# A change to a kernel

A Trainium2 kernel in Tile. Each change is traced through the code before it is run; then its result is given, and at the end why.

## The inputs

From the reference program:

~~~python
D_MODEL = 1024
BATCH = 1
SEQ = 1024
DEPTH = 2
N_HEADS = 16
N_KV_HEADS = 4
HEAD_DIM = 64
GROUP = N_HEADS // N_KV_HEADS
ATTN_WIDTH = N_HEADS * HEAD_DIM
KV_WIDTH = N_KV_HEADS * HEAD_DIM
WINDOW = 128
BLOCK = 128
ATTN_IN = 2 * ATTN_WIDTH + 2 * KV_WIDTH
POOL_WIDTH = D_MODEL
POOL_WINDOWS = (2, 4, 8, 16)
N_POOL_GROUPS = len(POOL_WINDOWS)
POOL_GC = POOL_WIDTH // N_POOL_GROUPS
POOL_IN = 2 * POOL_WIDTH
N_MIXERS = 2
N_A = (DEPTH + 1) // 2
N_B = DEPTH // 2
EPS = 1e-6
DEPTH_2 = 1
GRID_W = 64
N_META = 16
NA_HEADS = 8
NA_HEAD_DIM = 64
NA_WIDTH = NA_HEADS * NA_HEAD_DIM
NA_WIN_H = 8
NA_WIN_W = 16
HG_HEADS = 4
HG_DK = 128
HG_DV = 128
HG_KDIM = HG_HEADS * HG_DK
HG_VDIM = HG_HEADS * HG_DV
HG_CHUNK = 16
D_FF = 4 * D_MODEL
IN_SPLIT = (NA_WIDTH, NA_WIDTH, NA_WIDTH,
            HG_KDIM, HG_KDIM, HG_KDIM, HG_VDIM, HG_VDIM,
            D_MODEL, D_MODEL)
IN_COLS = sum(IN_SPLIT)
_drawn_inputs = setup_inputs
def setup_inputs(seed=0):
    out = dict(first_inputs(seed))
    for name, value in second_inputs(seed + 1).items():
        if name != "x":
            out[name + "_2"] = value
    return out
def setup_inputs(seed=0):
    import zlib
    import numpy as np
    out = dict(_drawn_inputs(seed))
    spreads = {}
    factors = {'attn_sinks': 8.0, 'hg_norm_2': 3.246, 'na_rpb_2': 8.0, 'hg_lb_logits_2': 3.477}
    for name, (base, spread) in spreads.items():
        noise = np.random.default_rng([zlib.crc32(name.encode()), seed]).standard_normal(out[name].shape)
        drawn = base * np.exp(spread * noise) if base else spread * noise
        out[name] = __import__('jax').numpy.asarray(drawn.astype(out[name].dtype))
    for name, factor in factors.items():
        out[name] = (out[name] * factor).astype(out[name].dtype)
    return out
~~~

## The kernel

This version passes the check below. Parts that the changes do not touch are left out, as marked.

~~~python
from contextlib import ExitStack
import concourse.bass as bass
import concourse.tile as tile
from concourse import mybir
from concourse.masks import make_identity
from concourse._compat import with_exitstack
F32 = mybir.dt.float32
F32R = mybir.dt.float32r
BF16 = mybir.dt.bfloat16
U8 = mybir.dt.uint8
I32 = mybir.dt.int32
AF = mybir.ActivationFunctionType
ALU = mybir.AluOpType
AX = mybir.AxisListType
PSUM = bass.MemoryType.PSUM
P = 128
T = 1024
D = 1024
NT = T // P
KT = D // P
# ... lines 21 to 24 left out
def fused_kernel(tc, a, out, stop=None, dbg=None):
    nc = tc.nc
    ctx = ExitStack()
    def f(x):
        return x.bitcast(F32)
# ... lines 30 to 32 left out
    const = ctx.enter_context(tc.tile_pool(name="const", bufs=1))
    small = ctx.enter_context(tc.tile_pool(name="small", bufs=6))
    wpool = ctx.enter_context(tc.tile_pool(name="wpool", bufs=3))
    xt = ctx.enter_context(tc.tile_pool(name="xt", bufs=1))
    ident = const.tile([P, P], F32, name="ident")
# ... lines 38 to 41 left out
    def load_w(*parts):
        raw = wpool.tile([P, 1024], F32, name="wraw", bufs=3)
        for view, src in parts:
            nc.sync.dma_start(out=view(raw), in_=src)
        return raw
# ... lines 47 to 66 left out
    def w_cols(w, c0):
        raw = load_w(cols(w, c0))
        return split_w(raw.rearrange("p (k c) -> p k c", k=KT), [KT, P])
    def w_rows(w, r0, nk, c0, nc_):
        per = 1024 // nc_
        outs = []
        for i in range(0, nk, per):
            n = min(per, nk - i)
            ra = r0 + i * P
            raw = load_w((lambda r: r[:, :n * nc_].rearrange("p (k c) -> p k c", k=n),
                          w[ra:ra + n * P, c0:c0 + nc_].rearrange("(k p) c -> p k c", p=P)))
            h, l = split_w(raw[:, :n * nc_].rearrange("p (k c) -> p k c", k=n), [n, nc_])
            outs += [(h[:, j, :], l[:, j, :]) for j in range(n)]
        return outs
    def mm3(ps, terms, first=True, last=True, chain=False):
# ... lines 82 to 88 left out
    def pair(hi, lo, *idx):
        return hi[idx], lo[idx]
    def split_evac(hi, lo, src, lo_eng=None):
        nc.scalar.copy(out=hi, in_=src)
        (lo_eng or nc.vector).tensor_tensor(out=lo, in0=src, in1=f(hi), op=ALU.subtract)
# ... lines 94 to 106 left out
    def rsqrt(ss, n, rows=P):
        hx, r, w_ = small3(ss.shape[-1])
        nc.vector.tensor_scalar(out=hx[:rows], in0=ss[:rows], scalar1=0.5 / n, scalar2=0.5 * EPS, op0=ALU.mult,
                                op1=ALU.add)
        newton(hx[:rows], r[:rows], w_[:rows])
        return r
    def rnorm(src, n, pool, tag="junk", rows=P, **kw):
        junk = pool.tile([P, 1024], BF16, name=tag, **kw)
        ss = small.tile([P, 1], F32, name="ss")
# ... lines 116 to 121 left out
        def at(self, k, sl):
            i = int(sl.start >= self.cut)
            assert i or sl.stop <= self.cut
            if i not in self.h:
                self.h[i] = xt.tile([P, KT, 512 if i else 528], F32R, name=f"xh{i}")
                self.l[i] = xt.tile([P, KT, 512 if i else 528], F32R, name=f"xl{i}")
            v = slice(sl.start - i * self.cut, sl.stop - i * self.cut)
            return self.h[i][:, k, v], self.l[i][:, k, v]
    def transposed(alloc, xn, gcol, xx, t0, off=0):
        n = len(xn) * P
        for k in range(KT):
            ps = alloc(k)[:, :n]
            for i, x_ in enumerate(xn):
                nc.tensor.transpose(ps[:, i * P:(i + 1) * P], x_[:, k * P:(k + 1) * P], ident)
            h, l = xx.at(k, slice(off + t0 * P, off + t0 * P + n))
            nc.scalar.activation(out=h, in_=ps, func=AF.Copy, scale=gcol[:, k:k + 1])
            nc.vector.scalar_tensor_tensor(out=l, in0=ps, scalar=gcol[:, k:k + 1], in1=f(h), op0=ALU.mult,
                                           op1=ALU.subtract)
# ... lines 140 to 143 left out
    def pieces_fm(ps_pool, xx, w, evac, cs=slice(0, T), cut=1):
# ... lines 145 to 157 left out
    def proj_fm(ps_pool, w, xx, evac, cs=slice(0, T)):
        run(pieces_fm(ps_pool, xx, lambda: w, evac, cs))
    def run(calls):
        for c_ in calls:
# ... lines 162 to 173 left out
    g_mix, g_mlp = vecs[:, 24:32], vecs[:, 32:40]
    rfin = const.tile([P, NT], F32, name="rfin")
# ... lines 176 to 179 left out
    def norm_into_xt(gcol, alloc, pool, xtag="xn", xbufs=5):
        xx = XT()
        def norms(half):
            xn = []
            for i, n in ((0, 4),) if half == 0 else ((0, 2), (2, 2)):
                ss = small.tile([P, n], F32, name="nm" if n == 2 else "ss4")
                for j in range(n):
                    junk = pool.tile([P, 1024], BF16, name="junk", bufs=1)
                    nc.scalar.activation(out=junk, in_=X[:, half * 4 + i + j, :], func=AF.Square,
                                         accum_out=ss[:, j:j + 1])
                r = rsqrt(ss, D)
                for j in range(n):
                    xr = pool.tile([P, D], F32, name=xtag, bufs=xbufs)
                    if j % 2:
                        nc.scalar.activation(out=xr, in_=X[:, half * 4 + i + j, :], func=AF.Copy, scale=r[:, j:j + 1])
                    else:
                        nc.vector.tensor_scalar_mul(xr, X[:, half * 4 + i + j, :], r[:, j:j + 1])
                    xn.append(xr)
            return xn
        def do(half, xn=None):
# ... lines 200 to 214 left out
        raw = load_w(*parts)
# ... lines 216 to 218 left out
        ps = ps_pool.tile([P, 512], F32, name="mm")
# ... lines 220 to 222 left out
    with lay:
        with ExitStack() as ph:
            kv = ph.enter_context(tc.tile_pool(name="kv", bufs=1))
            qp = ph.enter_context(tc.tile_pool(name="qp", bufs=2))
            sp = ph.enter_context(tc.tile_pool(name="sp", bufs=3))
            SB = 3
            psm = ph.enter_context(tc.tile_pool(name="psm", bufs=6 - SB, space=PSUM))
# ... lines 230 to 266 left out
                ssq = small.tile([P, n], F32, name="nm" if n == 2 else "ss4")
# ... lines 268 to 334 left out
                nm = small.tile([P, 2], F32, name="nm")
                rs = small.tile([P, 2], F32, name="rs")
# ... lines 337 to 360 left out
                ph_ = sp.tile([P, 2, 2, P], F32R, name="ph", bufs=2)
# ... lines 362 to 409 left out
        xpool = xp.enter_context(tc.tile_pool(name="xpool", bufs=1, side="right"))
        X = xpool.tile([P, NT, D], F32, name="X")
        up2 = xp.enter_context(tc.tile_pool(name="up2", bufs=1, side="right"))
        pst = xp.enter_context(tc.tile_pool(name="pst", bufs=4, space=PSUM))
        psm = xp.enter_context(tc.tile_pool(name="psm", bufs=4, space=PSUM))
# ... lines 415 to 423 left out
        xx, norms, norm_half = norm_into_xt(g_pool, lambda k: pst.tile([P, 512], F32, name="tp"), up2, "pp", 6)
        for kp in range(4):
# ... lines 426 to 429 left out
            for ch, t in ([(ch, t) for ch in range(2) for t in range(NT)] if kp < 3 else
# ... lines 431 to 435 left out
                if kp == 3 and (ch, t) == (1, 5):
                    xn = norms(0)
# ... lines 438 to 443 left out
    def add_out(ps_pool, terms, ws_by_ch, hook=None, scale=None, tiles=range(NT), half=None, by_ch=False):
        for t, ch in [(t, ch) for ch in range(2) for t in tiles] if by_ch else [(t, ch) for t in tiles for ch in range(2)]:
            csl = slice(ch * 512, ch * 512 + 512)
            ps = ps_pool.tile([P, 512], F32, name="mm")
            mm3(ps, list(zip(terms(t), ws_by_ch[ch])))
            if scale is None:
                nc.vector.tensor_tensor(out=X[:, t, csl], in0=X[:, t, csl], in1=ps, op=ALU.add)
            else:
                nc.vector.scalar_tensor_tensor(out=X[:, t, csl], in0=X[:, t, csl], scalar=scale[:, t:t + 1],
                                               in1=ps, op0=ALU.mult, op1=ALU.add)
            if half:
                half(t, ch)
            if hook and ch:
                hook(t)
    w2 = a["w_in_2"][0]
    dram = ctx.enter_context(tc.tile_pool(name="dram", bufs=1, space=bass.MemoryType.DRAM))
    d_h = dram.tile([NT, P, D], F32, name="d_h")
# ... lines 461 to 465 left out
    def bcast(pool, src, name):
        t_ = pool.tile([P, D], F32, name=name)
        nc.gpsimd.dma_start(out=t_, in_=src.partition_broadcast(P))
        return t_
    TOK = slice(NM, NM + T)
    MTOK = [slice(0, 264), slice(264, 528), slice(528, TM)]
    def gate(ps_pool, pool, g, cut=1, bufs=2, name="gate", w=None):
        def ev(ps, sl):
            st = pool.tile([P, T if name == "z" else 512], F32, name=name, bufs=bufs)[:, :512]
# ... lines 475 to 478 left out
    with ExitStack() as ph:
        pm = ph.enter_context(tc.tile_pool(name="pm", bufs=2))
        pn = ph.enter_context(tc.tile_pool(name="pn", bufs=1))
        up = ph.enter_context(tc.tile_pool(name="up", bufs=2))
# ... lines 483 to 496 left out
        for dst, src in ((4, 0), (0, 120), (124, 124)):
# ... lines 498 to 507 left out
        for g in range(4):
# ... lines 509 to 520 left out
            for j in range(2):
# ... lines 522 to 524 left out
                while step < win:
                    nxt = up.tile([P, 16 + T], F32, name="sum")
# ... lines 527 to 542 left out
            def mixed(hfs):
                for j in range(2):
                    w = w_cols(w_pin, 1024 + (2 * g + j) * P)
                    for hf in hfs:
                        proj_fm(psm, w, xx, lambda ps, sl: nc.scalar.activation(
                            out=zs[j][:, sl], in_=ps, func=AF.Silu), slice(hf * 512, hf * 512 + 512))
                wm = w_rows(w_mix[g], 0, 2, 0, 256)
                for j in range(2):
                    for hf in hfs:
                        sl = slice(hf * 512, hf * 512 + 512)
                        ps = psm.tile([P, 512], F32, name="mm")
                        mm3(ps, [((wm[k][0][:, j * P:(j + 1) * P], wm[k][1][:, j * P:(j + 1) * P]),
                                  (pp[k][0][:, sl], pp[k][1][:, sl])) for k in range(2)])
                        nc.vector.scalar_tensor_tensor(
                            out=zs[j][:, sl], in0=ps, scalar=c_scale[:, 2 * g + j:2 * g + j + 1], in1=zs[j][:, sl],
                            op0=ALU.mult, op1=ALU.mult)
                        split_evac(ms[j][0][:, sl], ms[j][1][:, sl], zs[j][:, sl])
                return [w_rows(w_pout, 2 * g * P, 2, ch * 512, 512) for ch in range(2)]
            def terms(t):
                return [(m[0][:, t * P:(t + 1) * P], m[1][:, t * P:(t + 1) * P]) for m in ms]
# ... lines 563 to 566 left out
        xn, sums, last = {}, {}, []
        def square(j, t):
            junk = up.tile([P, 1024], BF16, name="sum")
# ... lines 570 to 574 left out
        def group(t0, n):
            ss = [small.tile([P, n], F32, name="nm" if n == 2 else "ss4") for _ in range(2)]
# ... lines 577 to 579 left out
            def hook(t):
# ... lines 581 to 596 left out
                r2 = r[:, n:]
# ... lines 598 to 607 left out
        add_out(psm, terms, mixed((0,)), group(0, 4), tiles=range(4))
        wo = mixed((1,))
# ... lines 610 to 612 left out
        add_out(psm, terms, wo, group(4, 4), tiles=range(4, NT))
# ... lines 614 to 623 left out
    xx = x2
    with ExitStack() as ph:
        kp = ph.enter_context(tc.tile_pool(name="kp", bufs=1))
        pc = ph.enter_context(tc.tile_pool(name="pc", bufs=1))
        sp = ph.enter_context(tc.tile_pool(name="sp", bufs=4))
        bp = ph.enter_context(tc.tile_pool(name="bp", bufs=2))
        qp = ph.enter_context(tc.tile_pool(name="qp", bufs=2))
        psm = ph.enter_context(tc.tile_pool(name="psm", bufs=2, space=PSUM))
        pst = ph.enter_context(tc.tile_pool(name="pst", bufs=2, space=PSUM))
# ... lines 633 to 718 left out
        def na_scores(u, a_, bs):
# ... lines 720 to 727 left out
            ss = []
            for j in range(2):
                s = sp.tile([P, 400], F32, name="s")
                mx = small.tile([P, 1], F32, name="mx")
                rs = small.tile([P, 1], F32, name="rs1")
# ... lines 733 to 739 left out
        def na_transposes(u, a_, ss):
            vh, vl = u["v"]
            terms = []
# ... lines 743 to 747 left out
                p_h = sp.tile([P, 2, 2, P], F32R, name="ph")
# ... lines 749 to 783 left out
        ss, tm_ = {}, {}
# ... lines 785 to 813 left out
    if stop == "na":
        with tc.tile_pool(name="dbg", bufs=1) as dp:
            tt = dp.tile([P, 4, T], F32, name="tt")
# ... lines 817 to 820 left out
    with ExitStack() as ph:
        pc = ph.enter_context(tc.tile_pool(name="pc", bufs=1))
        gp = ph.enter_context(tc.tile_pool(name="gp", bufs=2))
        psm = ph.enter_context(tc.tile_pool(name="psm", bufs=2, space=PSUM))
        psa = ph.enter_context(tc.tile_pool(name="psa", bufs=4, space=PSUM))
        pst = ph.enter_context(tc.tile_pool(name="pst", bufs=2, space=PSUM))
        H, GB = 512, 4
# ... lines 828 to 830 left out
        xs_ = pc.tile([P, P], I32, name="xs_")
        nc.gpsimd.iota(xr_, pattern=[[1, P]], base=0, channel_multiplier=0)
        nc.gpsimd.iota(xs_, pattern=[[0, P]], base=0, channel_multiplier=1)
# ... lines 834 to 861 left out
        def forget(ps, F, K, d, hh):
            nc.scalar.activation(out=F, in_=ps, func=AF.Sigmoid)
            nc.scalar.activation(out=K, in_=ps, func=AF.Sigmoid, scale=-1.0)
            lo_, hi_ = lb[:, d, 0, hh:hh + 1], lb[:, d, 1, hh:hh + 1]
# ... lines 866 to 873 left out
        class Head:
            def __init__(self, hh):
                self.hh, self.t = hh, {}
            def tile(self, name, hf, shape=None, bufs=2):
                if (name, hf) not in self.t:
                    self.t[name, hf] = gp.tile(shape or [P, 2, H], F32, name=name, bufs=bufs)
                return self.t[name, hf]
# ... lines 881 to 903 left out
            def meta_state(self):
                n, ft, Km = 1, self.t["Fm", 0], self.t["Km", 0]
                while n < NM:
# ... lines 907 to 910 left out
                    if nb > 1:
                        nf = gp.tile([P, nb], F32, name=f"fm{nb}")
# ... lines 913 to 938 left out
            def level(self, l, hf):
                K, Q, A, tcur = [self.t[x_, hf] for x_ in ("K", "Q", "A", "tot")]
# ... lines 941 to 950 left out
                nc.vector.tensor_tensor(out=kp_, in0=kp_, in1=tot(tcur, ns, False, nb, n), op=ALU.mult)
                nc.vector.tensor_tensor(out=qp_, in0=qp_, in1=tot(tcur, ns, True, nb, n), op=ALU.mult)
                nxt = self.t["tot", hf] = gp.tile([P, 2, nb], F32, name=f"t{l}")
                tv = tcur.rearrange("p d (b h) -> p d b h", h=2)
                nc.vector.tensor_tensor(out=nxt, in0=tv[:, :, :, 0], in1=tv[:, :, :, 1], op=ALU.mult)
            def states(self, d, hf):
                K, tcur, Sf, Sb = self.t["K", hf], self.t["tot", hf], self.Sf, self.Sb
                tp = pst.tile([P, 512], F32, name="tp")
                for ch in range(4):
                    nc.tensor.transpose(tp[:, ch * P:(ch + 1) * P], K[:, d, ch * P:(ch + 1) * P], ident)
# ... lines 961 to 966 left out
                for ch in (range(4) if d == 0 else range(3, -1, -1)):
                    c, kv_ = hf * 4 + ch, kvp[:, ch * P:(ch + 1) * P]
                    if d == 0 and c + 1 < NT:
                        nc.vector.scalar_tensor_tensor(
                            out=Sf[:, c + 1, :], in0=Sf[:, c, :], scalar=tcur[:, 0, ch:ch + 1], in1=kv_,
                            op0=ALU.mult, op1=ALU.add)
                    elif d == 1 and c == NT - 1:
                        nc.vector.tensor_copy(out=Sb[:, c - 1, :], in_=kv_)
                    elif d == 1 and c > 0:
                        nc.vector.scalar_tensor_tensor(
                            out=Sb[:, c - 1, :], in0=Sb[:, c, :], scalar=tcur[:, 1, ch:ch + 1], in1=kv_,
                            op0=ALU.mult, op1=ALU.add)
            def output(self, hf):
# ... lines 980 to 982 left out
                for ch in range(4):
# ... lines 984 to 986 left out
                    nc.tensor.matmul(ops[:, csl], lhsT=Q[:, 1, csl], rhs=self.Sf[:, c, :], start=False,
                                     stop=(c == NT - 1))
                    if c < NT - 1:
                        nc.tensor.matmul(ops[:, csl], lhsT=Q[:, 0, csl], rhs=self.Sb[:, c, :], start=False, stop=True)
                ss = small.tile([P, 4], F32, name="ss4")
                sq = gp.tile([P, P], BF16, name="sq", bufs=1)
                for ch in range(4):
                    nc.scalar.activation(out=sq, in_=ops[:, ch * P:(ch + 1) * P], func=AF.Square,
                                         accum_out=ss[:, ch:ch + 1])
                r = rsqrt(ss, P)
                y = gp.tile([P, H], F32, name="kt")
                nc.vector.tensor_tensor(out=y.rearrange("p (c v) -> p c v", c=4),
                                        in0=ops.rearrange("p (c v) -> p c v", c=4),
                                        in1=r.unsqueeze(2).broadcast_to([P, 4, P]), op=ALU.mult)
                self.t["y", hf] = y
            def finish(self, hf):
                hh, y = self.hh, self.t["y", hf]
                tp = pst.tile([P, 512], F32, name="tp")
                for ch in range(4):
                    nc.tensor.transpose(tp[:, ch * P:(ch + 1) * P], y[:, ch * P:(ch + 1) * P], ident)
                sl = slice(hf * H, hf * H + H)
                oh_ = gp.tile([P, H], F32, name="oh")
                nc.vector.scalar_tensor_tensor(out=oh_, in0=tp, scalar=gn[:, hh:hh + 1], in1=self.t["gs", 0][:, sl],
                                               op0=ALU.mult, op1=ALU.mult)
                if hh < 3:
                    nc.sync.dma_start(out=d_hg[hh][:, sl], in_=oh_)
                else:
                    split_evac(*oo.at(7, sl), oh_)
            def scan(self):
                st = [self.meta_state] + [lambda hf=hf: self.begin(hf) for hf in range(2)]
                st += [lambda l=l, hf=hf: self.level(l, hf) for l in range(7) for hf in range(2)]
                st += [lambda d=d, hf=hf: self.states(d, hf) for d, hf in ((0, 0), (1, 1), (0, 1), (1, 0))]
                return st + [lambda: self.output(0), lambda: self.output(1)]
            def ends(self):
                return [lambda: self.finish(0), lambda: self.finish(1)]
        def weave(steps, fill):
            done = 0
            for i, st in enumerate(steps):
                st()
# ... lines 1026 to 1028 left out
        w_na, w_hg, w_o = a["w_na_out_2"][0], a["w_hg_out_2"][0], a["w_o_2"][0]
        def pair_cols(w, d_):
            raw = load_w(*[(lambda r, i=i: r[:, i * 512:(i + 1) * 512].rearrange("p (k c) -> p k c", k=4),
                            w[:, (d_ + i) * P:(d_ + i + 1) * P].rearrange("(k p) c -> p k c", p=P)) for i in range(2)])
            h, l = split_w(raw.rearrange("p (k c) -> p k c", k=KT), [KT, P])
            return [[(h[:, 4 * i + k, :], l[:, 4 * i + k, :]) for k in range(4)] for i in range(2)]
        wn = {}
        def y_na(d_, hf):
            if d_ not in wn:
                wn[d_], wn[d_ + 1] = pair_cols(w_na, d_)
            sl = slice(hf * 512, hf * 512 + 512)
            st = gp.tile([P, 512], F32, name="gate", bufs=GB)
            nc.sync.dma_start(out=st, in_=d_gate[d_][:, sl])
            ps = psm.tile([P, 512], F32, name="mm")
            mm3(ps, [(wn[d_][k], oo.at(k, sl)) for k in range(4)])
            nc.vector.scalar_tensor_tensor(out=st, in0=st, scalar=1.0, in1=ps, op0=ALU.add, op1=ALU.mult)
            nc.sync.dma_start(out=d_y[d_][:, sl], in_=st)
        def load_o(hf, src):
            sl = slice(hf * 512, hf * 512 + 512)
            for j in range(0, len(src), 2):
                pr = src[j:j + 2]
                raw = load_w(*[(lambda r, n=n: r[:, n * 512:(n + 1) * 512], d_[:, sl]) for n, (i, d_) in enumerate(pr)])
                for n, (i, d_) in enumerate(pr):
                    split_evac(*oo.at(i, sl), raw[:, n * 512:(n + 1) * 512])
        head = Head(0)
        run(head.projections())
        gates = [p_ for g in range(8, 16) for p_ in gate(psm, gp, g, 2, GB)]
        last = []
        for hh in range(3):
            nxt = Head(hh + 1)
            n = (10, 9, 9)[hh]
            fill = gates[:4] + head.out_gate() + nxt.projections() + gates[4:n]
            gates = gates[n:]
            st = head.scan()
            weave(st[:5] + last + st[5:], fill)
            last = head.ends()
            head = nxt
        oo = XT()
        og, ona_, ohg = head.out_gate(), [(i, d_na[i]) for i in range(4)], [(4 + i, d_hg[i]) for i in range(3)]
        fill = gates[:2] + og[:2] + [lambda: load_o(0, ona_)] + gates[2:] + og[2:] + [lambda: load_o(1, ona_)]
        fill += [lambda d_=d_ + i, hf=hf: y_na(d_, hf) for d_ in range(0, 8, 2) for hf in range(2) for i in range(2)]
        fill.insert(18, lambda: load_o(0, ohg))
        fill.insert(20, lambda: load_o(1, ohg))
        st = head.scan()
        weave(st[:3] + last + st[3:-1], fill[:-4])
        for c_ in (fill[-4], st[-1], fill[-3], *head.ends(), fill[-2], fill[-1]):
            c_()
    if stop == "hg":
        with tc.tile_pool(name="dbg", bufs=1) as dp:
            tt = dp.tile([P, 4, T], F32, name="tt")
            nc.sync.dma_start(out=tt, in_=d_hg.rearrange("c p t -> p c t"))
            dump("ohg", tt)
        ctx.close()
        return
# ... lines 1083 to 1112 stand in the diff
            mx, wh = [], pair_cols(w_hg, e)
            for i in range(2):
                m_h = gp.tile([P, T], F32R, name="mh", bufs=4)
                m_l = gp.tile([P, T], F32R, name="ml", bufs=4)
                mx.append((m_h, m_l))
                for hf in range(2):
                    sl = slice(hf * 512, hf * 512 + 512)
                    sg = []
                    for src in (d_gate[8 + e + i], d_y[e + i]):
                        g_ = gp.tile([P, 512], F32, name="sg", bufs=8)
                        nc.sync.dma_start(out=g_, in_=src[:, sl])
                        sg.append(g_)
                    ps = bank()
                    mm3(ps, [(wh[i][k], oo.at(4 + k, sl)) for k in range(4)])
                    nc.vector.tensor_tensor(out=sg[0], in0=ps, in1=sg[0], op=ALU.mult)
                    nc.vector.scalar_tensor_tensor(out=sg[0], in0=sg[1], scalar=0.5, in1=sg[0], op0=ALU.mult,
# ... lines 1129 to 1152 stand in the diff
        nc.scalar.copy(out=c_, in_=ps)
        return c_
    def add_bank(c_, ps):
        nc.vector.tensor_tensor(out=c_, in0=c_, in1=ps, op=ALU.add)
        return c_
    with ExitStack() as ph:
        xs = ph.enter_context(tc.tile_pool(name="xs", bufs=1, reuse_waits="tile"))
        sh = {i: [xs.tile([P, 4, 512], F32R, name=f"s{i}{n}") for n in "hl"] for i in (2, 3, 4)}
        act = {"A11": lambda k: xx.at(k, H0), "A12": lambda k: xx.at(4 + k, H0), "A22": lambda k: xx.at(4 + k, H1),
               "S1": lambda k: xx.at(k, H1)}
        for i in (2, 3, 4):
# ... lines 1164 to 1217 stand in the diff
            hv, lv = [t_[:, :n * P].rearrange("p (k c) -> p k c", k=n) for t_ in (hi, lo)]
# ... lines 1219 to 1262 stand in the diff
                fin[t] = st.tile([P, 2], F32, name="fin", bufs=NT)
            ss, csl = fin[t], slice(ch * 512, ch * 512 + 512)
            junk = st.tile([P, 1024], BF16, name="junk", bufs=1)
            nc.scalar.activation(out=junk[:, csl], in_=X[:, t, csl], func=AF.Square, accum_out=ss[:, ch:ch + 1])
            if (t, ch) != (NT - 1, 0):
                nc.gpsimd.tensor_tensor(out=X[:, t, csl], in0=X[:, t, csl], in1=nf[:, csl], op=ALU.mult)
        def finish(t):
            ss, tsl = fin[t], slice(t * P, (t + 1) * P)
            nc.vector.tensor_tensor(out=ss[:, :1], in0=ss[:, :1], in1=ss[:, 1:], op=ALU.add)
            r = rsqrt(ss[:, :1], D)
            if t < NT - 1:
                nc.scalar.activation(out=X[:, t, :], in_=X[:, t, :], func=AF.Copy, scale=r)
                nc.sync.dma_start(out=out[tsl, :], in_=X[:, t, :])
            else:
                nc.vector.scalar_tensor_tensor(out=X[:, t, :512], in0=X[:, t, :512], scalar=r, in1=nf[:, :512],
                                               op0=ALU.mult, op1=ALU.mult)
# ... lines 1279 to 1308 stand in the diff
            for i in range(2):
                hi = wpool.tile([P, 1024], F32R, name="whi").rearrange("p (k c) -> p k c", k=2)
                lo = wpool.tile([P, 1024], F32R, name="wlo").rearrange("p (k c) -> p k c", k=2)
                split_evac(hi, lo, b_[i], nc.gpsimd)
                res.append((hi, lo))
            return res
        def times(banks, s_, w_, first):
            for i in range(2):
                for t in range(4):
# ... lines 1318 to 1324 stand in the diff
                    dst = X[:, 4 * h + t, ch * 512:ch * 512 + 512]
                    nc.vector.tensor_tensor(out=dst, in0=dst, in1=banks[t], op=ALU.add)
                    if done and c == NCH - 1:
# ... lines 1328 to 1369 stand in the diff
        "w_down_2", "norm_mix_2", "norm_mlp_2", "norm_final_2", "hg_norm_2", "na_rpb_2", "hg_lb_logits_2"]
def kernel(**inputs):
    import numpy as _np
    import concourse.bacc as _bacc
    import concourse.tile as _tile
    from concourse.bass_utils import run_bass_kernel_spmd as _run
    nc = _bacc.Bacc("TRN2", target_bir_lowering=False, num_devices=1)
    arrays, args = {}, {}
    for name in _INS:
        v = _np.ascontiguousarray(inputs[name])
        arrays[f"in_{name}_dram"] = v
        args[name] = nc.dram_tensor(f"in_{name}_dram", v.shape, mybir.dt.from_np(v.dtype), kind="ExternalInput").ap()
    out = nc.dram_tensor("out_0_dram", (1, T, D), F32, kind="ExternalOutput").ap()
    with _tile.TileContext(nc) as tc:
        fused_kernel(tc, args, out[0])
    r = _run(nc, [arrays], core_ids=[0])
    return r.results[0]["out_0_dram"]
~~~

## The check

Each version is built for the chip and then run in the instruction-level simulator with its race detector on. The run must end, and the outputs must be finite and agree with the reference within bounds. A version can fail by a data race, a semaphore race, a deadlock, NaN or inf, wrong values, a read of memory that it has not written, or a refusal by the build. The simulator fills memory that was never written with NaN and refuses most reads of bytes that still belong to an earlier tile. Tile gives a tile its slot at its first write; tiles of one tag take their slots in the order in which the code first writes them, while other ready work may be reordered; a deadlock over slots is found when the kernel is built. The race detector takes semaphore waits and drains, with what follows from them, as order. Queue order serves between TensorE's matmuls and transposes, except in the row-tile case below; on another engine it does not order a compute instruction's write after an earlier compute instruction's read, whatever the distance. It also counts as data races, when nothing orders them, two engines on one PSUM bank and 32-partition quadrant, reads included; two matmuls from different row tiles of one tiling mode into one bank and quadrant; and two Pool instructions in which different Q7 cores both read or both write the same 16 partitions, the cores being counted from each operand's start partition. A wait on an engine's compute instruction covers its earlier compute instructions. Most reads of SBUF or PSUM bytes last written under another tensor's name are refused, padding included.

## Change 1, to the kernel above

~~~diff
--- before.py
+++ after.py
@@ -1083,30 +1083,36 @@
     w_up, w_dn = a["w_up_2"][0], a["w_down_2"][0]
     NPR = w_up.shape[1] // (2 * P)
     d_x = dram.tile([NT, P, D], F32, name="d_x")
-    d_u = dram.tile([2, 2, NPR, P, 512], F32, name="d_u")
+    d_u = {n: dram.tile([P, NPR, 512], F32, name=f"d_{n}") for n in ("A11", "A12", "A22", "S1", "S2", "S3", "S4")}
+    x0p = ctx.enter_context(tc.tile_pool(name="x0p", bufs=1))
     st = ctx.enter_context(tc.tile_pool(name="st", bufs=1, side="right", reuse_waits="tile"))
-    xs_ = ExitStack()
-    ctx.callback(xs_.close)
-    X = xs_.enter_context(tc.tile_pool(name="xpool2", bufs=1, side="right")).tile([P, NT, D], F32, name="X2")
+    x1_ = ExitStack()
+    ctx.callback(x1_.close)
+    x1p = x1_.enter_context(tc.tile_pool(name="x1p", bufs=1, side="right"))
+    xa, xb = x0p.tile([P, 4, D], F32, name="Xa"), x1p.tile([P, 4, D], F32, name="Xb")
+    class Halves:
+        def __getitem__(self, i):
+            return (xb if i[1] >= 4 else xa)[i[0], i[1] % 4, i[2]]
+    X = Halves()
+    ALL = slice(0, P)
     psm = ctx.enter_context(tc.tile_pool(name="psm", bufs=8, space=PSUM))
     xx = XT()
     def bank():
         return psm.tile([P, 512], F32, name="mm")
     def stage():
-        return st.tile([P, 512], F32, name="st", bufs=8)
-    def norms(half):
-        for i, n in ((0, 4),) if half == 0 else ((0, 2), (2, 2)):
-            ss = small.tile([P, n], F32, name="nm" if n == 2 else "ss4")
-            xn = [X[:, half * 4 + i + j, :] for j in range(n)]
-            for j in range(n):
-                junk = st.tile([P, 1024], BF16, name="junk", bufs=1)
-                nc.scalar.activation(out=junk, in_=xn[j], func=AF.Square, accum_out=ss[:, j:j + 1])
-            r = rsqrt(ss, D)
-            for j in range(n):
-                if j % 2:
-                    nc.scalar.activation(out=xn[j], in_=xn[j], func=AF.Copy, scale=r[:, j:j + 1])
-                else:
-                    nc.vector.tensor_scalar_mul(xn[j], xn[j], r[:, j:j + 1])
+        return st.tile([P, 512], F32, name="st", bufs=10)
+    def norms(t0, n):
+        ss = small.tile([P, n], F32, name="nm" if n == 2 else "ss4")
+        xn = [X[ALL, t0 + j, slice(0, D)] for j in range(n)]
+        for j in range(n):
+            junk = st.tile([P, 1024], BF16, name="junk", bufs=1)
+            nc.scalar.activation(out=junk, in_=xn[j], func=AF.Square, accum_out=ss[:, j:j + 1])
+        r = rsqrt(ss, D)
+        for j in range(n):
+            if j % 2:
+                nc.scalar.activation(out=xn[j], in_=xn[j], func=AF.Copy, scale=r[:, j:j + 1])
+            else:
+                nc.vector.tensor_scalar_mul(xn[j], xn[j], r[:, j:j + 1])
     with ExitStack() as ph:
         gp = ph.enter_context(tc.tile_pool(name="gp", bufs=2))
         def mixed(e):
@@ -1129,24 +1135,31 @@
                                                    op1=ALU.add)
                     split_evac(m_h[:, sl], m_l[:, sl], sg[0])
             return mx
+        def terms(mx):
+            return lambda t: [(m[0][:, t * P:(t + 1) * P], m[1][:, t * P:(t + 1) * P]) for m in mx]
+        def wo(e):
+            return [w_rows(w_o, e * P, 2, ch * 512, 512) for ch in range(2)]
         def last_hook(t):
-            nc.sync.dma_start(out=d_x[t], in_=X[:, t, :])
+            nc.sync.dma_start(out=d_x[t], in_=X[ALL, t, slice(0, D)])
             if t == 5:
-                norms(0)
+                norms(0, 4)
             if t == 6:
-                transposed(lambda k: bank(), [X[:, i, :] for i in range(4)], g_mlp, xx, 0)
-        mx = mixed(0)
-        for e in range(0, KT, 2):
-            nxt = mixed(e + 2) if e < KT - 2 else None
-            if e == 0:
-                for t in range(NT):
-                    nc.sync.dma_start(out=X[:, t, :], in_=d_h[t])
-            wo = [w_rows(w_o, e * P, 2, ch * 512, 512) for ch in range(2)]
-            if e == KT - 2:
+                transposed(lambda k: bank(), [X[ALL, i, slice(0, D)] for i in range(4)], g_mlp, xx, 0)
+        m0 = mixed(0)
+        m1 = mixed(2)
+        for t in range(NT):
+            nc.sync.dma_start(out=X[ALL, t, slice(0, D)], in_=d_h[t])
+        add_out(psm, terms(m0), wo(0), scale=rfin)
+        m0 = mixed(4)
+        add_out(psm, terms(m1), wo(2), by_ch=True)
+        m1 = mixed(6)
+        for hf in range(2):
+            tiles = range(hf * 4, hf * 4 + 4)
+            add_out(psm, terms(m0), wo(4), tiles=tiles, by_ch=True)
+            w6 = wo(6)
+            if hf:
                 wu0 = w_cols(w_up, 0)
-            add_out(psm, lambda t: [(m[0][:, t * P:(t + 1) * P], m[1][:, t * P:(t + 1) * P]) for m in mx], wo,
-                    last_hook if e == KT - 2 else None, rfin if e == 0 else None, by_ch=e == KT - 4)
-            mx = nxt
+            add_out(psm, terms(m1), w6, last_hook, tiles=tiles)
     H0, H1 = slice(0, 512), slice(512, 1024)
     def copy_out(ps):
         c_ = stage()
@@ -1164,54 +1177,56 @@
             act[f"S{i}"] = lambda k, i=i: (sh[i][0][:, k, :], sh[i][1][:, k, :])
         def product(ps, s_, w_, first):
             mm3(ps, [((w_[0][:, k, :], w_[1][:, k, :]), act[s_](k)) for k in range(4)], first, True, chain=True)
-        def activated(src, h, j, p):
+        def activated(src):
             c_ = src if src.tensor.name.startswith("st") else stage()
             nc.scalar.activation(out=c_, in_=src, func=AF.Relu)
             nc.scalar.activation(out=c_, in_=c_, func=AF.Square)
-            nc.sync.dma_start(out=d_u[h, j, p], in_=c_)
+            return c_
         def first_two(p, w_):
             b_, a_ = bank(), bank()
             product(b_, "A11", [v[:, 0:4, :] for v in w_], True)
-            p1 = copy_out(b_)
+            u11 = copy_out(b_)
             product(a_, "A12", [v[:, 4:8, :] for v in w_], True)
-            activated(add_bank(p1, a_), 0, 0, p)
-            return b_
+            u11 = activated(add_bank(u11, a_))
+            nc.scalar.dma_start(out=d_u["A11"][:, p, :], in_=u11)
+            return b_, u11
         NF = 4
-        fa = X[:, 0:4, :].rearrange("p t (a c) -> p (t a) c", a=2)
+        fa = xa.rearrange("p t (a c) -> p (t a) c", a=2)
         open_ = {0: first_two(0, wu0)}
+        norms(4, 2)
         for k in range(KT):
             h, l = xx.at(k, H0)
             nc.gpsimd.tensor_tensor(out=fa[:, k, :], in0=f(h), in1=f(l), op=ALU.add)
-        norms(1)
-        xn = [X[:, 4 + i, :] for i in range(4)]
+        norms(6, 2)
         def turned(k):
             ps = bank()
-            for i, x_ in enumerate(xn):
-                nc.tensor.transpose(ps[:, i * P:(i + 1) * P], x_[:, k * P:(k + 1) * P], ident)
+            for i in range(4):
+                nc.tensor.transpose(ps[:, i * P:(i + 1) * P], xb[:, i, k * P:(k + 1) * P], ident)
             return ps
         def sums(j):
             pa, pb = turned(j), turned(4 + j)
-            a21, s1, s2 = stage(), stage(), stage()
-            nc.scalar.activation(out=a21, in_=pa, func=AF.Copy, scale=g_mlp[:, j:j + 1])
+            ga, gb = g_mlp[:, j:j + 1], g_mlp[:, 4 + j:5 + j]
+            s3, a21, s2 = stage(), stage(), stage()
+            def fused(out_, ps, g_, y_, op):
+                nc.vector.scalar_tensor_tensor(out=out_, in0=ps, scalar=g_, in1=y_, op0=ALU.mult, op1=op)
+            fused(s3, pa, ga, fa[:, j, :], ALU.subtract)
+            nc.scalar.activation(out=a21, in_=pa, func=AF.Copy, scale=ga)
+            fused(s2, pb, gb, s3, ALU.add)
+            split_evac(sh[2][0][:, j, :], sh[2][1][:, j, :], s2)
+            fused(a21, pb, gb, a21, ALU.add)
+            split_evac(*xx.at(j, H1), a21)
             h, l = xx.at(4 + j, H1)
-            nc.scalar.activation(out=h, in_=pb, func=AF.Copy, scale=g_mlp[:, 4 + j:5 + j])
-            nc.vector.scalar_tensor_tensor(out=s1, in0=pb, scalar=g_mlp[:, 4 + j:5 + j], in1=a21, op0=ALU.mult,
-                                           op1=ALU.add)
-            nc.vector.scalar_tensor_tensor(out=l, in0=pb, scalar=g_mlp[:, 4 + j:5 + j], in1=f(h), op0=ALU.mult,
-                                           op1=ALU.subtract)
-            nc.vector.tensor_tensor(out=s2, in0=s1, in1=fa[:, j, :], op=ALU.subtract)
-            split_evac(*xx.at(j, H1), s1)
-            nc.gpsimd.tensor_tensor(out=a21, in0=fa[:, j, :], in1=a21, op=ALU.subtract)
-            split_evac(sh[2][0][:, j, :], sh[2][1][:, j, :], s2)
+            nc.scalar.activation(out=h, in_=pb, func=AF.Copy, scale=gb)
+            fused(l, pb, gb, f(h), ALU.subtract)
+            split_evac(sh[3][0][:, j, :], sh[3][1][:, j, :], s3, nc.gpsimd)
             nc.vector.tensor_tensor(out=s2, in0=fa[:, 4 + j, :], in1=s2, op=ALU.subtract)
-            split_evac(sh[3][0][:, j, :], sh[3][1][:, j, :], a21, nc.gpsimd)
-            split_evac(sh[4][0][:, j, :], sh[4][1][:, j, :], s2)
+            split_evac(sh[4][0][:, j, :], sh[4][1][:, j, :], s2, nc.gpsimd)
         for j in range(4):
+            if j:
+                open_[j] = first_two(j, w_cols(w_up, 2 * j * P))
             sums(j)
-            if j < NF - 1:
-                open_[j + 1] = first_two(j + 1, w_cols(w_up, 2 * (j + 1) * P))
-        xs_.close()
-        wp2 = ph.enter_context(tc.tile_pool(name="wp2", bufs=6, side="right", reuse_waits="tile"))
+        x1_.close()
+        wp2 = ph.enter_context(tc.tile_pool(name="wp2", bufs=4, side="right", reuse_waits="tile"))
         def split_group(view, n):
             hi = wpool.tile([P, 1024], F32R, name="whi")
             lo = wpool.tile([P, 1024], F32R, name="wlo")
@@ -1219,44 +1234,61 @@
             nc.scalar.copy(out=hv, in_=view)
             nc.gpsimd.tensor_tensor(out=lv, in0=view, in1=f(hv), op=ALU.subtract)
             return hv, lv
-        def sub(out_, x_, y_, op=ALU.subtract):
+        def vec(out_, x_, y_, op):
             nc.vector.tensor_tensor(out=out_, in0=x_, in1=y_, op=op)
-        def pair(p):
-            r1, r2 = [wp2.tile([P, KT, P], F32, name="raw") for _ in range(2)]
-            for r_, i in ((r1, 0), (r2, 1)):
+            return out_
+        def raw():
+            return wpool.tile([P, 1024], F32, name="wraw", bufs=3).rearrange("p (k c) -> p k c", k=KT)
+        def raws(p):
+            rs = [wp2.tile([P, KT, P], F32, name="raw") if p else raw() for _ in range(2)]
+            for r_, i in zip(rs, (0, 1)):
                 nc.sync.dma_start(out=r_, in_=cols(w_up, (2 * p + i) * P)[1])
-            tt = wpool.tile([P, 1024], F32, name="wraw", bufs=3).rearrange("p (k c) -> p k c", k=KT)
+            return rs
+        def pair(p, r1, r2):
             lo_, hi_ = slice(0, 4), slice(4, 8)
+            tt = raw()
             if p not in open_:
                 open_[p] = first_two(p, split_group(r1, KT))
-            sub(r2[:, lo_], r2[:, hi_], r2[:, lo_])
-            sub(tt[:, lo_], r2[:, lo_], r1[:, lo_], ALU.add)
-            sub(tt[:, hi_], r2[:, hi_], tt[:, lo_])
-            sub(r1[:, hi_], r1[:, hi_], tt[:, lo_])
-            b_, c_ = open_.pop(p), bank()
+            vec(r2[:, lo_], r2[:, lo_], r2[:, hi_], ALU.subtract)
+            vec(tt[:, lo_], r1[:, lo_], r2[:, lo_], ALU.subtract)
+            vec(tt[:, hi_], r2[:, hi_], tt[:, lo_], ALU.subtract)
+            vec(r1[:, hi_], r1[:, hi_], tt[:, lo_], ALU.subtract)
+            (b_, u11), c_ = open_.pop(p), bank()
             g = split_group(tt, KT)
             product(b_, "S2", [v[:, lo_] for v in g], False)
-            u2 = copy_out(b_)
+            u12 = copy_out(b_)
             product(c_, "S1", [v[:, hi_] for v in g], True)
-            p5 = copy_out(c_)
+            u22 = copy_out(c_)
             g = split_group(r2, KT)
             product(b_, "S3", [v[:, lo_] for v in g], False)
-            activated(add_bank(p5, b_), 1, 1, p)
+            u22 = activated(add_bank(u22, b_))
+            nc.scalar.dma_start(out=d_u["A22"][:, p, :], in_=u22)
             product(c_, "S4", [v[:, hi_] for v in g], False)
-            activated(add_bank(u2, c_), 0, 1, p)
+            u12 = activated(add_bank(u12, c_))
+            nc.scalar.dma_start(out=d_u["A12"][:, p, :], in_=u12)
             g = split_group(r1[:, hi_], 4)
             product(b_, "A22", g, False)
-            activated(b_, 1, 0, p)
+            u21 = activated(b_)
+            nxt = raws(p + 2) if p + 2 < NPR else None
+            s3 = vec(stage(), u21, u11, ALU.subtract)
+            nc.sync.dma_start(out=d_u["S3"][:, p, :], in_=s3)
+            s1 = vec(u21, u21, u22, ALU.add)
+            nc.sync.dma_start(out=d_u["S1"][:, p, :], in_=s1)
+            s2 = vec(stage(), u22, s3, ALU.add)
+            nc.sync.dma_start(out=d_u["S2"][:, p, :], in_=s2)
+            s4 = vec(stage(), u12, s2, ALU.subtract)
+            nc.sync.dma_start(out=d_u["S4"][:, p, :], in_=s4)
+            return nxt
+        rs = {0: raws(0), 1: raws(1)}
         for p in range(NPR):
-            pair(p)
+            rs[p + 2] = pair(p, *rs.pop(p))
     with ExitStack() as ph:
+        bb = ph.enter_context(tc.tile_pool(name="bb", bufs=4, reuse_waits="tile"))
         X = ph.enter_context(tc.tile_pool(name="xpool3", bufs=1, reuse_waits="tile")).tile([P, NT, D], F32, name="X3")
-        bb = ph.enter_context(tc.tile_pool(name="bb", bufs=4, reuse_waits="tile"))
-        ba = ph.enter_context(tc.tile_pool(name="ba", bufs=8, side="right", reuse_waits="tile"))
-        for ch in range(2):
-            for t in range(NT):
-                nc.scalar.dma_start(out=X[:, t, ch * 512:ch * 512 + 512], in_=d_x[t][:, ch * 512:ch * 512 + 512])
-        nf = bcast(st, a["norm_final_2"], "nf")
+        ba = ph.enter_context(tc.tile_pool(name="ba", bufs=1, side="right", reuse_waits="tile"))
+        blocks = [xa[:, 2 * i:2 * i + 2, :].rearrange("p t (a c) -> p (t a) c", a=2) for i in range(2)]
+        blocks.append(ba.tile([P, 4, 512], F32, name="ub"))
+        nf = ba.tile([P, D], F32, name="nf")
         fin = {}
         def half_done(t, ch):
             if t not in fin:
@@ -1279,30 +1311,41 @@
                 nc.sync.dma_start(out=out[tsl, :512], in_=X[:, t, :512])
                 nc.scalar.activation(out=X[:, t, 512:], in_=X[:, t, 512:], func=AF.Copy, scale=r)
                 nc.scalar.dma_start(out=out[tsl, 512:], in_=X[:, t, 512:])
+        NCH = NPR // 4
         wd = w_dn.rearrange("(q j p) c -> p q j c", j=2, p=P)
-        xtag = [0]
-        def two(pool, name):
-            return [pool.tile([P, 2, 512], F32, name=name) for _ in range(2)]
-        def load_u(h, j, c):
-            b_ = two(ba, "ub")
-            for i in range(2):
-                q = 4 * c + 2 * i
-                nc.sync.dma_start(out=b_[i], in_=d_u[h, j, q:q + 2].rearrange("q p t -> p q t"))
-            return b_
-        def load_wd(dst, j, n, c):
+        seq = [(c, s_) for c in range(NCH) for s_ in ("A11", "A12", "S2", "S1", "S4", "S3", "A22")]
+        def load_a(n):
+            if n < len(seq):
+                c, s_ = seq[n]
+                nc.sync.dma_start(out=blocks[n % 3], in_=d_u[s_][:, 4 * c:4 * c + 4, :])
+        def load_w(dst, j, n, c):
             for i in range(2):
                 q = 4 * c + 2 * i
                 nc.sync.dma_start(out=dst[i], in_=wd[:, q:q + 2, j, n * 512:n * 512 + 512])
             return dst
-        def each(out_, x_, y_, op=ALU.subtract):
+        def load_w11(c):
+            return load_w([wpool.tile([P, 1024], F32, name="wraw", bufs=3).rearrange("p (k c) -> p k c", k=2)
+                           for _ in range(2)], 0, 0, c)
+        def load_w21(c):
+            return load_w([bb.tile([P, 2, 512], F32, name="wb") for _ in range(2)], 1, 0, c)
+        def load_w2(c):
+            wx = xt.tile([P, KT, 512], F32, name="xh1")
+            w12, w22 = [[wx[:, 4 * n + 2 * i:4 * n + 2 * i + 2, :] for i in range(2)] for n in range(2)]
+            load_w(w22, 1, 1, c)
+            load_w(w12, 0, 1, c)
+            return w12, w22
+        def load_x(h, ch):
+            for t in range(4 * h, 4 * h + 4):
+                nc.sync.dma_start(out=X[:, t, ch * 512:ch * 512 + 512], in_=d_x[t][:, ch * 512:ch * 512 + 512])
+        def less(out_, x_, y_):
             for i in range(2):
-                nc.vector.tensor_tensor(out=out_[i], in0=x_[i], in1=y_[i], op=op)
-        def split_a(b_):
-            t_ = xt.tile([P, KT, 512], F32R, name=("xh0", "xl0", "xl1")[xtag[0] % 3])
-            xtag[0] += 1
+                nc.vector.tensor_tensor(out=out_[i], in0=x_[i], in1=y_[i], op=ALU.subtract)
+        def split_a(n):
+            t_ = xt.tile([P, KT, 512], F32R, name=("xh0", "xl0", "xl1")[n % 3])
             for i in range(2):
                 h, l = t_[:, 2 * i:2 * i + 2, :], t_[:, 4 + 2 * i:6 + 2 * i, :]
-                split_evac(h, l, b_[i])
+                split_evac(h, l, blocks[n % 3][:, 2 * i:2 * i + 2, :])
+            load_a(n + 3)
             return t_
         def split_b(b_):
             res = []
@@ -1318,7 +1361,16 @@
                     tsl = slice(t * P, (t + 1) * P)
                     mm3(banks[t], [((s_[:, 2 * i + k, tsl], s_[:, 4 + 2 * i + k, tsl]), (w_[i][0][:, k, :], w_[i][1][:, k, :]))
                                    for k in range(2)], first and i == 0, i == 1, chain=True)
-        NCH = NPR // 4
+        load_a(0)
+        w11 = load_w11(0)
+        load_a(1)
+        w21 = load_w21(0)
+        w12, w22 = load_w2(0)
+        load_x(0, 0)
+        load_a(2)
+        load_x(0, 1)
+        load_x(1, 1)
+        load_x(1, 0)
         for c in range(NCH):
             def into(banks, h, ch, done=False):
                 for t in range(4):
@@ -1328,42 +1380,36 @@
                         half_done(4 * h + t, ch)
                         if ch == 1 - h:
                             finish(4 * h + t)
-            w11 = load_wd([wpool.tile([P, 1024], F32, name="wraw", bufs=3).rearrange("p (k c) -> p k c", k=2)
-                           for _ in range(2)], 0, 0, c)
-            a11 = load_u(0, 0, c)
-            w21 = load_wd(two(bb, "wb"), 1, 0, c)
-            a12 = load_u(0, 1, c)
-            wx = xt.tile([P, KT, 512], F32, name="xh1")
-            w12, w22 = [[wx[:, 4 * n + 2 * i:4 * n + 2 * i + 2, :] for i in range(2)] for n in range(2)]
-            load_wd(w22, 1, 1, c)
-            load_wd(w12, 0, 1, c)
-            a21 = load_u(1, 0, c)
-            a22 = load_u(1, 1, c)
-            B = [bank() for _ in range(4)]
-            A_ = [bank() for _ in range(4)]
-            times(B, split_a(a11), split_b(w11), True)
+            n = 7 * c
+            B, A_, C = [[bank() for _ in range(4)] for _ in range(2)] + [None]
+            times(B, split_a(n), split_b(w11), True)
             into(B, 0, 0)
-            each(w12, w22, w12)
-            each(a21, a21, a22, ALU.add)
-            times(A_, split_a(a12), split_b(w21), True)
+            less(w12, w12, w22)
+            times(A_, split_a(n + 1), split_b(w21), True)
             into(A_, 0, 0, True)
-            each(w11, w12, w11, ALU.add)
-            each(a11, a21, a11)
-            times(B, split_a(a11), split_b(w11), False)
+            less(w11, w11, w12)
+            times(B, split_a(n + 2), split_b(w11), False)
             into(B, 0, 1)
-            each(w21, w21, w11)
-            each(a12, a12, a11)
-            each(w11, w22, w11)
-            each(a11, a22, a11)
+            less(w21, w21, w11)
+            less(w11, w22, w11)
             C = [bank() for _ in range(4)]
-            times(C, split_a(a21), split_b(w11), True)
+            times(C, split_a(n + 3), split_b(w11), True)
             into(C, 1, 1)
-            times(C, split_a(a12), split_b(w22), False)
+            if c < NCH - 1:
+                w11 = load_w11(c + 1)
+                w21_ = load_w21(c + 1)
+            else:
+                nc.gpsimd.dma_start(out=nf, in_=a["norm_final_2"].partition_broadcast(P))
+            times(C, split_a(n + 4), split_b(w22), False)
             into(C, 0, 1, True)
-            times(B, split_a(a11), split_b(w12), False)
+            times(B, split_a(n + 5), split_b(w12), False)
             into(B, 1, 1, True)
-            times(B, split_a(a22), split_b(w21), False)
+            if c < NCH - 1:
+                w12, w22 = load_w2(c + 1)
+            times(B, split_a(n + 6), split_b(w21), False)
             into(B, 1, 0, True)
+            if c < NCH - 1:
+                w21 = w21_
     ctx.close()
 _INS = ["x", "norm_g", "attn_w_in", "attn_sinks", "attn_w_out", "pool_w_in", "pool_w_mix", "pool_scale",
         "pool_w_out", "final_g", "meta_tokens_2", "w_in_2", "w_na_out_2", "w_hg_out_2", "w_o_2", "w_up_2",
~~~

### Trace

1. The diff, hunk by hunk.
 - Hunk 1: `d_u` becomes seven DRAM tiles `[P, NPR, 512]`. `X2` (32 KiB) becomes `Xa` (left, 16 KiB) and `Xb` (right, 16 KiB) behind `Halves`. Tag `st` goes from 8 to 10 slots. `norms(t0, n)` replaces `norms(half)`.
 - Hunk 2: the output projection is unrolled over e = 0, 2, 4, 6, with the last two pairs run per token half. New helpers are `terms(mx)` and `wo(e)`.
 - Hunk 3: `first_two` also returns `u11`. `fa` views `xa`. `sums` is rewritten, and `wp2` goes from 6 to 4.
 - Hunk 4: `raw`, `raws` and a new `pair` form S1 to S4 of the activations. `ba` now holds `ub` (8 KiB) and `nf` (4 KiB).
 - Hunks 5 to 7: `load_a`, `load_w`, `load_w2` and `load_x` prefetch the down operands. The `nf` load moves into the chunk loop, and the algebra uses the stored sums.

2. `Halves`. `add_out` evaluates `X[:, t, csl]`, so `i` is `(slice(None), t, csl)`. t = 0 gives `xa[.., 0, ..]`, t = 5 gives `xb[.., 1, ..]`, t = 7 gives `xb[.., 3, ..]`. The `d_h` DMAs write all eight tokens before `add_out(psm, terms(m0), wo(0), scale=rfin)`. Closed.

3. Does rebinding a helper break a closure? `def load_w(dst, j, n, c)` replaces the `load_w(*parts)` that `w_cols`, `w_rows` and `pair_cols` use. The `def` executes in the last phase, and no printed line after it calls those three. `terms`, `wo` and `pair` are rebound after the earlier users have run. Closed.

4. Slots of `mh`/`ml`, `bufs=4`. `mixed(0)` takes 2 and `mixed(2)` takes 2. `mixed(4)` follows the `add_out` that reads m0, and `mixed(6)` follows the one that reads m1. For `whi`, in the second half `w6` holds 2 and `wu0` holds 1, which makes 3 of 3. The two of `wo(4)` are last read by the preceding `add_out`. No cycle.

5. Space, changed parts in KiB. `st`: before, 8 x 2 + junk 2 + nf 4 = 22; after, 10 x 2 + 2 = 22.
 - Mixed phase: X 32 and `gp` 48 are as before.
 - `xs` phase: 48 + 32 before `x1_.close()`, as before. After it, before: 48 + wp2 24; after: 48 + Xa 16 + wp2 16 = 80, which equals the former peak of 48 + 32.
 - Last phase, before: X3 32 + bb 16 + ba 32 = 80; after: 16 + 32 + 16 + 12 = 76.
 No peak grows.

6. Are 10 `st` slots enough? The long-lived tiles are `u11` of p = 0, 1, 2, 3. In `sums(2)`, `u11` 0 to 2 and three temporaries make 6. At `pair(0)` four `u11` are live, then `u12`, `u22`, `u21`, `s3`, `s2` and `s4` make 10 of 10. `s1` is written in place into `u21`. At p = 1 the `u11` count is 3, and at p = 4 onward it is 1. Would a strict ring hang, since tile 11 would want `u11(0)`'s slot? The passing code holds the banks of `open_[0]` while the other banks of `mm` cycle past eight allocations, so slots come from whichever are free. Closed, with none to spare.

7. Banks: at j = 3 there are four open `b_`, plus `pa`, `pb` or one `a_`. `pair(0)` adds `c_`, giving 5. In the down loop `B`, `A_` and `C` take 12 allocations, but `C` is made after `into(A_, 0, 0, True)`, so 8 are live at most.

8. Raw weight slots. `raws(0)` takes two `wraw`, and `tt` the third. `raws(1)` takes two `wp2` slots and `raws(2)` the other two. `raws(3)` is issued in `pair(1)` after `split_group(r1[:, hi_], 4)`, the last read of that pair's tiles. At p = 14 and 15 `nxt` is None. Closed.

9. Up algebra. `r2[lo]` = B12-B22, `tt[lo]` = B11-B12+B22 = T2, `tt[hi]` = B22-T2 = B12-B11 = T1, `r1[hi]` = B21-T2. In `sums`, `s3` = A21-A11, `s2` = A22+s3, `a21` = A21+A22, and then A12-s2. Results: b_ = P1 + S2·T2, copied as `u12`; c_ = S1·T1, copied as `u22`. Adding S3·(B12-B22) to b_ gives C22 = u22 + b_. Adding S4·B22 to c_ gives C12. Adding A22·(B21-T2) leaves C21 in b_. Each factor's sign flips together with its partner. Correct.

10. Activation sums: `s3` = u21-u11, `s1` = u21+u22, `s2` = u22+s3, `s4` = u12-s2. Each is stored under its own name at `[:, p, :]`. `load_a` reads `4c:4c+4` of 16, and c = 3 ends at 16. Shapes are `[P, 4, 512]` on both sides.

11. Down algebra: `w12` = B12-B22, `w11` = B11-w12 = T2, `w21` = B21-T2, `w11` = B22-T2 = T1. C11 = P1+P2; C12 = U2 + (P5+P3); C22 = P5+U3; C21 = U3 + A22·(B21-T2). The order of `seq` matches splits n to n+6. Correct.

12. Prefetch: `load_a(n + 3)` writes `blocks[n % 3]` after `split_a(n)` has read it. `load_w2(c + 1)` takes tag `xh1` after `split_b(w12)`, the last read of the old tile. `w21_` has two further `wb` slots, and the old `w21` is still read by the n+6 step. Closed.

13. `nf`. Its tile is made by `nf = ba.tile([P, D], F32, name="nf")`, which writes nothing. The only write is `nc.gpsimd.dma_start(out=nf, ...)` in the `else` of `if c < NCH - 1:`, with NCH = 16/4 = 4, so it runs only at c = 3, after `into(C, 1, 1)`. Who reads it first? `half_done` has `nc.gpsimd.tensor_tensor(out=X[:, t, csl], in0=X[:, t, csl], in1=nf[:, csl], op=ALU.mult)`, called under `if done and c == NCH - 1:`.

14. By hand: at c = 0, 1, 2 the condition is false. At c = 3 the calls run `into(B, 0, 0)` with done False, then `into(A_, 0, 0, True)`. There t = 0 calls `half_done(0, 0)`, and `(0, 0) != (7, 0)`, so `nf[:, 0:512]` is read. The same follows for t = 1, 2, 3. Only later, after the S2 and S1 products, does the code write `nf`. Does an earlier line fill it? The old `nf = bcast(st, a["norm_final_2"], "nf")` is removed, and no other printed write exists.

15. Could scheduling move the DMA ahead? The read precedes the write in the code, so a tracked dependency can only make the DMA wait for the read. Four reads therefore meet bytes never written as `nf`; that part of the right side earlier carried `Xb` or `wp2` tiles.

16. Weighing. Algebra, slots, banks and space close. The certain fault is the read of `nf` by `half_done(0, 0)` in the last chunk, before its only load. It is met on every schedule. NaN or wrong values would only follow from that read, so the forecast is a refused read of unwritten or foreign bytes.

Verdict before the run: it reads memory that it has not written, or goes out of bounds (chance of passing: 3 in 100).

### Result

The version read memory that it had not written, or went out of bounds.

~~~text
RuntimeError: Attempt to read data for sbuf tensor nf_18353 (id: 2119) accessed memory that's potentially conflicting with
  - raw_18045 (line 1243, 
~~~

## Trying a fix

Steps 13 to 16 found it. The message's `nf_18353` is the tile that `half_done(0, 0)` reads at c = 3; `raw_18045`, line 1243, is an earlier tile overlapping those bytes. The list is cut there. A repair must fill `nf` before c = 3's first `half_done`.

~~~diff
--- before.py
+++ after.py
@@ -1399,5 +1399,5 @@
                 w11 = load_w11(c + 1)
                 w21_ = load_w21(c + 1)
-            else:
+            if c == NCH - 2:
                 nc.gpsimd.dma_start(out=nf, in_=a["norm_final_2"].partition_broadcast(P))
             times(C, split_a(n + 4), split_b(w22), False)
~~~

With NCH = 4 the load now stands once in the code at c = 2, before every `half_done` and `finish`, so Tile makes their reads wait for it. It adds no tile, so slots, banks and space keep their counts. The DMA must still wait for the `raw` tiles whose bytes `nf` takes over. The remaining risk is a fault that the refused read hid, such as wrong values in the rewritten products; the trace found their algebra sound. Chance of passing: 87 in 100.

The patched version passed the check.

The pass confirms that a load issued at c = 2 gives the reads in c = 3 a written `nf`. It shows a clean run in the simulator, not on a chip, where the patched version was not run. The patch cures the fault and adds no other order. It gives up only the load's place in the last chunk. The load could also stand just before the loop, after `load_x(1, 0)`.

## Why change 1 failed

The deciding rule is the check's: most reads of memory that was not written, or was last written under another tensor's name, are refused. Tile could not help, because it orders accesses as the code writes them: a write placed after a read can only wait for it. Before the change, `nf = bcast(st, a["norm_final_2"], "nf")` stood ahead of the loop. A chip would be harmed (not run): by the code, leftover bytes would scale the first 512 columns of token tiles 0 to 3.

The trace in hindsight. The forecast was right, and by the right cause. Steps 13 and 14 decided it, and the count of four reads holds, since `into(B, 0, 1)` and `into(C, 1, 1)` leave `done` False. Step 15 left the former owner open between `Xb` and `wp2` tiles; line 1243 is the line in `raws` that makes the `wp2` tiles. The failing version was built before it ran, and a deadlock over slots or a lack of space would have stopped the build, so the build already bears out the slot and space steps in that respect. The failing run does not test what lies past that read, the algebra included; the pass of the patched version, which differs only in when `nf` is loaded, supports it. Step 6 took the free choice of slots from a passing use, not from a printed rule. Its "none to spare" is false: ten tiles are named in `pair(0)`, but `u11` of p = 0 is last read for `s3`, and `u21` by the DMA of `s1`, both before `s2` is written, so at most eight are needed at once.

To carry over. When a load is moved out of a prologue into a branch of a loop that also consumes the tile, find the trip in which the tile is first read and check that the load stands before that read in the same trip, or fires in an earlier one.
